# A change to a kernel

A Trainium2 kernel in raw Bass. Each change is traced through the code before it is run; then its result is given, and at the end why.

## The inputs

From the reference program:

~~~python
D_MODEL = 2048
BATCH = 1
SEQ = 256
DEPTH = 2
CHUNK = 64
N_EVEN = (DEPTH + 1) // 2
N_ODD = DEPTH // 2
DN_ALPHA = (2 * DEPTH) ** 0.25
DN_BETA = (8 * DEPTH) ** -0.25
LN_EPS = 1e-5
A_WIDTH = D_MODEL // 2
A_HEAD = 64
A_HEADS = A_WIDTH // A_HEAD
A_DECAY_LORA = 64
A_ICL_LORA = 64
A_GATE_LORA = 160
A_SIZES = (A_WIDTH, A_WIDTH, A_WIDTH, A_DECAY_LORA, A_ICL_LORA, A_GATE_LORA)
A_COLS = sum(A_SIZES)
A_GN_EPS = 64e-5
B_WIDTH = D_MODEL // 2
B_BLOCKS = 16
B_BLOCK = B_WIDTH // B_BLOCKS
B_CONV = 4
B_C = 8.0
B_COLS = 2 * B_WIDTH
EVEN_COLS = A_COLS + B_COLS
C_HEADS = 16
C_HEAD_DIM = 128
C_Q_RANK = 512
C_KV_RANK = 256
IDX_HEADS = 16
IDX_DIM = 64
TOPK_MAX = 256
Q_BLOCK = 128
ODD_SIZES = (C_Q_RANK, C_KV_RANK, IDX_DIM, IDX_HEADS)
ODD_COLS = sum(ODD_SIZES)
REL_BUCKETS = 32
REL_MAX_DIST = 128
D_FF = 5632
FFN_CONV = 3
PLE_DIM = 256
HEAD_DIM = 128
BLOCK = 128
WINDOW = 128
RMS_EPS = 1e-6
NEG_INF = -1e30
SWA_HEADS = 8
SWA_KV_HEADS = 2
MLA_HEADS = 4
MLA_V_DIM = 128
def setup_inputs(seed=0):
    out = dict(first_inputs(seed))
    for name, value in second_inputs(seed + 1).items():
        if name != "x":
            out[name + "_2"] = value
    return out
def setup_inputs(seed=0):
    import zlib
    import numpy as np
    out = dict(_drawn_inputs(seed))
    spreads = {}
    factors = {'rel_bias': 3.522,
     'ffn_conv_b': 5.077,
     'a_w2': 8.0,
     'a_a0': 6.912,
     'a_k_k': 8.0,
     'a_k_a': 8.0,
     'a_gn_g': 8.0,
     'a_gn_b': 8.0,
     'b_conv_b': 3.688,
     'b_b_r': 8.0,
     'b_b_i': 8.0,
     'c_q_norm': 8.0,
     'c_kv_norm': 8.0,
     'c_kidx_g': 8.0,
     'c_kidx_b': 8.0,
     'norm_g_2': 4.74,
     'swa_sink_2': 8.0,
     'mla_q_norm_2': 8.0,
     'mla_kv_norm_2': 8.0,
     'diff_subln_2': 8.0,
     'final_norm_2': 2.863}
    for name, (base, spread) in spreads.items():
        noise = np.random.default_rng([zlib.crc32(name.encode()), seed]).standard_normal(out[name].shape)
        drawn = base * np.exp(spread * noise) if base else spread * noise
        out[name] = __import__('jax').numpy.asarray(drawn.astype(out[name].dtype))
    for name, factor in factors.items():
        out[name] = (out[name] * factor).astype(out[name].dtype)
    return out
~~~

## The kernel

This version passes the check below. Parts that the changes do not touch are left out, as marked.

~~~python
from contextlib import ExitStack
import numpy as np
import concourse.bass as bass
from concourse import mybir
T = 256
P = 128
D = 2048
DT = D // P
DFF = 5632
FT = DFF // P
DEPTH = 2
ALPHA = float((2 * DEPTH) ** 0.25)
# ... lines 13 to 78 left out
def mixer_jobs():
# ... lines 80 to 162 left out
    return {key: j for j, key in enumerate(order)}
def build(nc, dram, out):
# ... lines 165 to 174 left out
    for name, n, _ in WEIGHTS:
        PIECE0[name], UNIT0[name], STEP0[name] = g, u, s
        if name in UNITS:
            units, per = UNITS[name]
            steps = 2 * n if name in SPLIT else max(n, units)
            if name in SPLIT:
                HALF0[name] = halves
                piece_done += [("w_lo", halves + 2 * (k + 1)) for k in range(n)]
# ... lines 183 to 195 left out
    with ctx:
        def sb(name, words):
            return ctx.enter_context(nc.sbuf_tensor(name, [P, words], F))
        ring = sb("ring", R3 * SLOT)
        vec = sb("vec", NVEC)
        mat = sb("mat", NMAT)
        omm = sb("omm", 27)
        omka = sb("omka", 8)
        spl = sb("spl", 6 * 8)
        relb = sb("relb", 16)
        posr = sb("posr", T)
        posc = sb("posc", 2)
        posi = ctx.enter_context(nc.sbuf_tensor("posi", [P, T + 2], mybir.dt.int32))
        small = sb("small", 64)
        pc = sb("pc", 8 * 4)
        sumbuf = sb("sumbuf", R3 * 2 * T)
        xtra = sb("xtra", 9 * T)
        FR = mybir.dt.float32r
        arena = nc.sbuf_base + (-nc.sbuf_base) % 32
        sb("arena", 2 * DT * T + SCR + 2 * T)
        X = DT * T
        def named(name, at_, width, dt=F):
            return nc.alloc_sbuf_tensor_at(name, [P, width], dt, offset=arena + 4 * at_)
        xa, xb, scr = named("xa", 0, X), named("xb", X, X), named("scr", 2 * X, SCR)
        xa_r, xb_r = named("xa_r", 0, X, FR), named("xb_r", X, X, FR)
        scr_r, spl_r = named("scr_r", 2 * X, 2 * HHW, FR), named("spl_r", 2 * X + SPL, 8192, FR)
        dsp_r = named("dsp_r", 2 * X + 2 * HHW, 4 * FC * P, FR)
        rstd = named("rstd", 2 * X + SCR, 2 * T)
        all_r = named("all_r", 0, 2 * X + SCR, FR)
        scrv = scr_r[:, :].rearrange("p (a t) -> p a t", t=T)
        allv = all_r[:, :].rearrange("p (a t) -> p a t", t=T)
        xav = xa[:, :].rearrange("p (a t) -> p a t", t=T)
        xbv = xb[:, :].rearrange("p (a t) -> p a t", t=T)
        bank = [ctx.enter_context(nc.psum_tensor(f"bank{i}", [P, 512], F)) for i in range(R3 + MB)]
        def tiles(at, n, t=T):
            return scr[:, at:at + n * t].rearrange("p (a t) -> p a t", t=t)
        def v(name, i=0, n=1):
            return vec[:, VCOL[name] + i:VCOL[name] + i + n]
        def m(name, w=128, at=0):
            return mat[:, MCOL[name] + at:MCOL[name] + at + w]
        def spread(ap, n, w=T):
            return ap.rearrange("p (a o) -> p a o", o=1).broadcast_to([P, n, w])
        def repeat(ap, n):
            return ap.rearrange("p (o w) -> p o w", o=1).broadcast_to([ap.shape[0], n, ap.shape[1]])
        names = ["g_done", "mb_done", "in_vec", "in_mat", "in_x", "first_hi", "first_lo", "in_p", "in_bias", "bias_out", "out_done",
                 "dve", "act", "setup", "x_ready", "mixed", "ln_sum", "ln_add", "ln_res", "pg_sig", "out_res", "ln_cent", "ln_sq", "ln_var", "ln_std",
                 "z_act", "z_dve", "xc_act", "xc_done", "up_act", "up_gelu", "up_h", "pg_m", "pg_act", "h_up", "lam_e",
                 "rg_sig", "rg_la", "rg_exp", "rg_a2", "rg_sqrt", "rg_gate",
                 "wa_tanh", "wa_sig", "xc_used", "kk_rec", "k_d", "kk_sq", "kk_sum", "kk_sqrt", "bon", "cum_l", "cum_e", "cum_d", "e_used",
                 "elem", "kb_tok", "tm", "mn", "nfin", "xq", "yq", "sq",
                 "gn_c", "gn_s", "gn_e", "gn_q", "gn_r", "zv_gate", "gate_g", "in_lg", "yb_hi", "yb_lo", "yb_done",
# ... lines 247 to 253 stand in the diff
        w_ready = [ctx.enter_context(nc.semaphore(f"w_ready{i}")) for i in range(R3)]
        bank_free = [ctx.enter_context(nc.semaphore(f"bank_free{i}")) for i in range(R3)]
        mb_free = [ctx.enter_context(nc.semaphore(f"mb_free{i}")) for i in range(MB)]
        block = ctx.enter_context(nc.Block())
        def slot_of(g):
            return ring[:, (g % R3) * SLOT:(g % R3 + 1) * SLOT]
        def wt(g, kt, cols):
            return slot_of(g)[:, 0:kt * cols].rearrange("p (k n) -> p k n", n=cols)
        def unit_bank(u):
            return bank[u % R3]
        def job_bank(j):
            return bank[R3 + j % MB]
        def job_free(j):
            return mb_free[j % MB]
        def freed(j):
            return j // MB + 2
        def rounds(eng, n, body):
            q, r = divmod(n, R3)
            if q < 2:
                q, r = 0, n
            if q:
                with eng.Fori(0, q) as i:
                    for k in range(R3):
                        body(k, i)
            for k in range(r):
                body(q * R3 + k, 0)
        def index(k, i, scale=1):
            return (i * (R3 * scale) + k * scale) if not isinstance(i, int) else k * scale
        def at(base, k, i, per):
            return base + k * per if isinstance(i, int) else i * (R3 * per) + (base + k * per)
        def steps_of(name):
            return 8 if name[:4] == "down" else 2
        def pick(ap, idx):
            return ap[:, idx:idx + 1] if isinstance(idx, int) else ap[:, ds(idx, 1)]
        def pick_tile(ap, idx, n=1):
            return ap[:, idx:idx + n, :] if isinstance(idx, int) else ap[:, ds(idx, n), :]
        Z = tiles(0, 27)
        ZR, ZK, ZV, WAG = Z[:, 0:8], Z[:, 8:16], Z[:, 16:24], Z[:, 24:27]
        GG = BM = tiles(6912, 8)
        KM = ZK
        GATE = tiles(8960, 8)
        RSIG, GAP = ZR, ZV
        SIGA, ISIG = xav[:, 0:8], xav[:, 8:16]
        CUM = ISIG
        XT = xtra[:, 0:8 * T].rearrange("p (a t) -> p a t", t=T)
        SIGW = xbv[:, 0:8]
        SE = sumbuf[:, 0:3 * T].rearrange("p (b t) -> p b t", t=T)
        KNB = sumbuf[:, 3 * T:5 * T]
        GNB = [sumbuf[:, (3 + n) * T:(4 + n) * T] for n in range(2)]
        LG = scr[:, SPL + 4096:SPL + 6144].rearrange("p (k n) -> p k n", n=P)
        VTOK = scr[:, 13056:15104].rearrange("p (t c) -> p t c", t=2)
        YT = tiles(15104, 16)
        XC = xbv[:, 0:8]
        KZ = xbv[:, 8:16]
# ... lines 308 to 329 left out
        KEEP = xav[:, 0:2]
# ... lines 331 to 336 left out
        CT = xav[:, 14:16]
# ... lines 338 to 359 left out
        SV, RV = xtra[:, 4 * T:5 * T], xtra[:, 5 * T:6 * T]
# ... lines 361 to 401 left out
        SOURCE = {"ea": xav, "eb": xav, "ec": xav, "up0": xav, "od_in": xbv, "up1": xbv, "in20": xbv, "in21": xbv, "ib0": xbv, "ib1": xbv}
        RHS = {name: (SOURCE[name], rtiles(all_r, hi), rtiles(all_r, lo)) for name, (hi, lo) in HI_LO.items()
               if name in SOURCE}
        RHS.update({"ev_out": (YT, rtiles(scr_r, 4864), rtiles(scr_r, 0)),
                    "pg0": (xav, rtiles(scr_r, 5632), rtiles(scr_r, 9728)),
                    "od_out": (QQ, rtiles(scr_r, 6144), rtiles(scr_r, 10240)),
                    "pg1": (xbv, rtiles(scr_r, 5632), rtiles(scr_r, 9728))})
# ... lines 409 to 446 left out
        @block.sync
        def _(sp):
# ... lines 449 to 536 left out
        @block.tensor
        def _(pe):
            mm = nc.tensor.matmul
            def product(name, n_units=None, k0=0, after=None, last_half=None):
                u0, n = UNIT0[name], R_SPLIT.index(name)
                _, rhi, rlo = RHS[name]
                tile_order = [4 * part + j for part in parts_of(name) for j in range(4)]
                def unit(k, i):
                    u = u0 + k
                    pe.wait_ge(bank_free[u % R3], i * 2 + (2 * (u // R3) + 2))
                    for half in range(2):
# ... lines 548 to 553 left out
                        pe.wait_ge(S["w_hi"], at(HALF0[name] + half + 1, k, i, 2))
# ... lines 555 to 558 left out
                        pe.wait_ge(S["w_lo"], at(HALF0[name] + half + 1, k, i, 2))
# ... lines 560 to 589 left out
            def wide_half(name, k, half, i, first=False, count=1):
                _, rhi, rlo = RHS[name]
# ... lines 592 to 595 left out
                pe.wait_ge(S["w_hi"], at(HALF0[name] + half + 1, k, i, 2))
                early = 12 if name[:4] == "out2" else DT
                def from_high(first_, last):
                    for kk in range(first_, last):
                        if kk % 4 == 0:
                            pe.wait_ge(S["r_hi"], 4 * R_SPLIT.index(name) + kk // 4 + 1)
                        mm(main, WHI[half][:, kk, :], rhi[:, kk, :], start=kk == 0, stop=False,
                           skip_group_check=True)
                def from_low(first_, last):
                    for kk in range(first_, last):
                        if kk % 4 == 0:
                            pe.wait_ge(S["r_lo"], 4 * R_SPLIT.index(name) + kk // 4 + 1)
# ... lines 608 to 619 left out
                pe.wait_ge(S["w_lo"], at(HALF0[name] + half + 1, k, i, 2))
# ... lines 621 to 626 left out
            def both_halves(name, high, low, units):
                n, first = R_SPLIT.index(name), HALF0[name]
                _, rhi, rlo = RHS[name]
# ... lines 630 to 632 left out
                pe.wait_ge(S["w_hi"], first + 2)
                pe.wait_ge(S["w_lo"], first + (2 if name in FIRST_SECOND_HALF else 1))
                def tiles_of(part):
                    return range(4 * part, 4 * part + 4)
                def high_high(half, part):
                    pe.wait_ge(S["r_hi"], 4 * n + part + 1)
                    for kk in tiles_of(part):
                        mm(high[half], whi[half][:, kk, :], rhi[:, kk, :], start=kk == 0, stop=False, skip_group_check=True)
                def low_high(half, part):
                    if half and not part:
                        pe.wait_ge(S["w_lo"], first + 2)
# ... lines 644 to 646 left out
                def high_low(half, part):
                    pe.wait_ge(S["r_lo"], 4 * n + part + 1)
# ... lines 649 to 690 left out
            def down(name, after, last_half):
                l = int(name[4])
                def unit(k):
                    for piece in range(4):
                        pe.wait_ge(S["hh_hi"], 6 * l + H_SPLIT[piece])
                        for half in range(2):
                            u = wide_unit(name, k, half)
                            b = unit_bank(u)
                            main, _ = sums(b, name)
# ... lines 700 to 704 left out
                            pe.wait_ge(S["w_hi"], ready)
# ... lines 706 to 708 left out
                            pe.wait_ge(S["w_lo"], ready)
# ... lines 710 to 716 left out
            def resident(name, k, u, pairs, stepper):
                pe.wait_ge(bank_free[u % R3], 2 * (u // R3) + 2)
                for half, terms in pairs:
                    for n, (lhsT, rhs) in enumerate(terms):
# ... lines 721 to 730 left out
            def acc(out, terms):
                for n, (lhsT, rhs) in enumerate(terms):
# ... lines 733 to 739 left out
            def norm_sums(n, name, x, res, k):
                mean, mu, var = [(f"ln{n}_{job}", 0) for job in ("mean", "mu", "var")]
# ... lines 742 to 745 left out
                if k == 6:
# ... lines 747 to 749 left out
                    for i in range(8, 12):
                        mm(b[:, 0:T], m("ones"), res[:, i, :], start=i == 8, stop=False, skip_group_check=True)
                if k == 7:
                    b = job_bank(JOB[var])
                    for i in range(14, 16):
                        pe.wait_ge(*evicted_tile(name, n, i))
                        one = mm(job_bank(JOB[mu])[:, 0:T], m("ones"), res[:, i, :], start=False, stop=i == 15,
# ... lines 757 to 759 left out
                        pe.wait_ge(S["ln_sq"], 7 * n + i - 8)
                        one = mm(b[:, 0:T], m("ones"), x[:, i, :], start=False, stop=i == 15, skip_group_check=True)
                    done(one)
            def earlier_sums(n, name, x, res):
                b = job_bank(JOB[(f"ln{n}_mu", 0)])
                pe.wait_ge(*evicted(name, n, 6))
                for i in range(12, 14):
                    mm(b[:, 0:T], m("ones"), res[:, i, :], start=False, stop=False, skip_group_check=True)
# ... lines 768 to 771 left out
            def ffn(l, x, res):
# ... lines 773 to 778 left out
                def after(k):
# ... lines 780 to 783 left out
                    norm_sums(2 * l + 1, f"down{l}", x, res, k)
                down(f"down{l}", after, lambda: earlier_sums(2 * l + 1, f"down{l}", x, res))
# ... lines 786 to 788 left out
            def first_piece():
                _, rhi, _ = RHS["ea"]
# ... lines 791 to 795 left out
                for q in range(4):
                    pe.wait_ge(S["r_hi"], 4 * n + q + 1)
                    pe.wait_ge(S["r_lo"], 4 * n + q + 1)
                    for half in range(2):
                        main, _ = sums(banks[half], "ea")
                        if q < 3:
                            pe.wait_ge(S["first_hi"], 2 * q + half + 1)
                        else:
                            pe.wait_ge(S["w_hi"], half + 1)
# ... lines 805 to 809 left out
                        else:
                            pe.wait_ge(S["w_lo"], half + 1)
# ... lines 812 to 817 left out
            for p in range(EV_HALVES):
# ... lines 819 to 832 left out
                if 20 <= p < 24:
# ... lines 834 to 838 left out
                    sides = [(open_job((key, k)), slice(64 * j, 64 * j + 64)) for j, key in enumerate(("lw", "la"))]
# ... lines 840 to 904 left out
            _, ev_hi, ev_lo = RHS["ev_out"]
            def second_half(unit, tile, part):
# ... lines 907 to 910 left out
                pe.wait_ge(S["r_lo"], 4 * EVN + part + 1)
# ... lines 912 to 918 left out
            def first_half(unit):
                outs = [unit_bank(EV0 + unit)[:, tile * T:(tile + 1) * T] for tile in range(2)]
                count = HALF0["ev_out"] + 2 * unit + 1
                for tile in range(2):
                    pe.wait_ge(S["w_hi"], count + tile)
                    for j in range(8):
                        if j % 4 == 0:
                            pe.wait_ge(S["r_hi"], 4 * EVN + 3 + j // 4)
                        mm(outs[tile], WHI[unit][:, 8 * tile + j, :], ev_hi[:, j, :], start=False, stop=False,
                           skip_group_check=True)
                    pe.wait_ge(S["w_lo"], count + tile)
# ... lines 930 to 932 left out
                for tile in range(2):
                    for j in range(8):
                        if j % 4 == 0:
                            pe.wait_ge(S["r_lo"], 4 * EVN + 3 + j // 4)
# ... lines 937 to 946 left out
            def pairs(tt, q):
                for kind, (left, which) in enumerate(((BM, 0), (BM, 1), (KM, 0), (KM, 1))):
# ... lines 949 to 1008 left out
            def from_state(c):
                _, ch = rows_of(c)
# ... lines 1011 to 1018 left out
            def solve(c):
                _, ch = rows_of(c)
# ... lines 1021 to 1108 left out
            def ev_after(k):
                norm_sums(0, "ev_out", xav, xbv, k)
# ... lines 1111 to 1113 left out
            product("ev_out", k0=2, after=ev_after, last_half=lambda: earlier_sums(0, "ev_out", xav, xbv))
            ffn(0, xav, xbv)
# ... lines 1116 to 1186 left out
            for t in range(16 + 4):
# ... lines 1188 to 1200 left out
                if 0 <= t - 2 < 16:
# ... lines 1202 to 1204 left out
                    for n, src in enumerate((0, P, 2 * P)):
# ... lines 1206 to 1223 left out
            product("od_out", after=lambda k: norm_sums(2, "od_out", xbv, xav, k),
                    last_half=lambda: earlier_sums(2, "od_out", xbv, xav))
            ffn(1, xbv, xav)
            for l in range(2):
# ... lines 1228 to 1297 left out
                pe.wait_ge(S["rope_done"], l + 1)
                for s in range(SLOTS):
# ... lines 1300 to 1308 left out
                    if transposed(e):
                        pe.wait_ge(S["t_p"], 20 * l + e + 1)
# ... lines 1311 to 1332 left out
                    if s in DN_SLOTS:
                        j = DN_SLOTS.index(s)
                        pe.wait_ge(S["d_sq"], 2 * l + j + 1)
# ... lines 1336 to 1339 left out
        @block.scalar
        def _(act):
# ... lines 1342 to 1345 left out
            def rhs(name, first=0, last=4):
                src, hi, _ = RHS[name]
                for part in parts_of(name)[first:last]:
# ... lines 1349 to 1351 left out
                    A(hi[:, sl, :], src[:, sl, :], ACT.Copy).then_inc(S["r_hi"], 1)
            def fresh(name, k):
# ... lines 1354 to 1358 left out
                src = xbv if name == "pg0" else xav
                for i in range(2 * k, 2 * k + 2):
# ... lines 1361 to 1364 left out
                    if i % 4 == 3:
                        one.then_inc(S["r_hi"], 1)
# ... lines 1367 to 1371 left out
            def split(name, k, i, per=1, which=(0, 1), count=1, steps=None):
                g = PIECE0[name] + k
                high, _, kt = halves_of(name)
# ... lines 1375 to 1378 left out
                for half in which:
                    if k or not isinstance(i, int):
                        act.wait_ge(S["g_done"], steps or value(STEP0[name] - 1 + half))
                    elif HALF0[name]:
# ... lines 1383 to 1385 left out
                        act.wait_ge(S["w_lo"], HALF0[name] - (0 if mixed else 1 - half))
                    A(high[half], w[:, :, half * P:(half + 1) * P], ACT.Copy).then_inc(S["w_hi"], count)
            def split_ahead(name):
                g = PIECE0[name]
                act.wait_ge(w_ready[g % R3], 16 * (g // R3 + 1))
                A(first_weights(name, 1)[0], wt(g, DT, 2 * P)[:, :, P:2 * P], ACT.Copy).then_inc(S["w_hi"], 1)
            def rounded(l, c):
                act.wait_ge(S["up_h"], FT * l + HCUT[c + 1] + R3)
                A(low_part(c), hidden_part(HH, c), ACT.Copy).then_inc(S["hh_r"], 1)
            def high_in_place(l, c):
                act.wait_ge(S["hh_lo"], 6 * l + c + 1)
                A(hidden_part(HHI, c), hidden_part(HH, c), ACT.Copy).then_inc(S["hh_hi"], 1)
            def down(l):
                name = f"down{l}"
                for piece, parts in enumerate(((2,), (3, 4), (5,), ())):
# ... lines 1401 to 1417 left out
            def lows(name, k, half, i, dst, count=1):
                b = unit_bank(wide_unit(name, k, half))
                act.wait_ge(S["g_done"], at(STEP0[name] + half + 1, k, i, 2))
                A(dst, sums(b, name)[1], ACT.Copy).then_inc(S["low_act"], count)
# ... lines 1422 to 1439 left out
            def normed(name, n, x, res):
# ... lines 1441 to 1450 left out
                def square(first, last):
                    A(x[:, first:last, :], res[:, first:last, :], ACT.Square).then_inc(S["ln_sq"], 1)
# ... lines 1453 to 1457 left out
                def high(part):
                    for i in range(4 * part, min(4 * part + 4, 14)):
                        if i % 4 == 0 or i == 2:
                            act.wait_ge(S["ln_y"], 5 * n + (i // 2 + 1 if i < 4 else part + 2))
                        A(x[:, i, :], x[:, i, :], ACT.Identity, bias=v(bias, DT * l + i), scale=v(gain, DT * l + i))\
                            .then_inc(S["x_act"], 1)
                    act.wait_ge(S["x_act"], 14 * n + min(4 * part + 4, 14))
                    if part == 3:
                        act.wait_ge(S["x_two"], 2 * n + 2)
                    sl = slice(4 * part, 4 * part + 4)
                    A(RHS[nxt][1][:, sl, :], x[:, sl, :], ACT.Copy).then_inc(S["r_hi"], 1)
# ... lines 1469 to 1500 left out
            def ffn(l, x):
# ... lines 1502 to 1528 left out
                normed(f"down{l}", 2 * l + 1, x, xbv if l == 0 else xav)
# ... lines 1530 to 1556 left out
            for q in range(4):
# ... lines 1558 to 1561 left out
                for half in range(2):
                    A(WHI[half][:, part, :], w_first[:, part, half * P:(half + 1) * P], ACT.Copy)\
                        .then_inc(S["first_hi"] if q < 3 else S["w_hi"], 1)
# ... lines 1565 to 1597 left out
            for p in range(EV_HALVES + 1):
# ... lines 1599 to 1632 left out
                if p == 29:
                    for i in range(8):
                        A(KZ[:, i, :], ZK[:, i, :], ACT.Copy, scale=v("kk", i)).then_inc(S["kk_r"], 1)
# ... lines 1636 to 1638 left out
                if p == 33:
# ... lines 1640 to 1642 left out
                    for i in range(8):
                        A(ZV[:, i, :], SIGA[:, i, :], ACT.Identity, bias=omka[:, i:i + 1], scale=v("ka", i))\
                            .then_inc(S["k_a"], 1)
# ... lines 1646 to 1671 left out
            def first_half(unit):
                w = wt(PIECE0["ev_out"] + unit, DT, 2 * P)
                act.wait_ge(S["yb_done"], unit + 1)
                for tile in range(2):
                    A(WHI[unit][:, 8 * tile:8 * tile + 8, :], w[:, 0:8, tile * P:(tile + 1) * P], ACT.Copy)\
                        .then_inc(S["w_hi"], 1)
# ... lines 1678 to 1753 left out
            normed("ev_out", 0, xav, xbv)
            ffn(0, xav)
# ... lines 1756 to 1823 left out
            normed("od_out", 2, xbv, xav)
            ffn(1, xbv)
# ... lines 1826 to 1828 left out
            for l in range(2):
# ... lines 1830 to 1847 left out
                if l == 0:
                    act.wait_ge(S["rope_r"], 1)
                    A(RS, RS, ACT.Sin).then_inc(S["sincos"], 1)
                    A(RC, RC, ACT.Sin).then_inc(S["sincos"], 1)
                    act.wait_ge(S["dl_s"], 1)
                    A(small[:, 40:44], small[:, 40:44], ACT.Exp).then_inc(S["dl_e"], 1)
# ... lines 1854 to 1870 left out
                for s in range(SLOTS):
# ... lines 1872 to 1884 left out
                        rhs(f"out2{l}", 2, 3)
                        split(f"out2{l}", 0, 0, 1, (0,))
                        act.wait_ge(S["g2_act"], 16 * l + s - GATE_SLOT - 1)
                        lows(later, k + 1, 0, 0, SU[:, (s + 1) % 3, 0, :])
                    e = s - 1
                    if transposed(e):
                        key = (f"PT{l}", e)
                        b = job_wait(key)
                        seq = e if e < 12 else 12 + (e - 12) // 2
                        prev = seq - 2
                        if prev >= 0:
                            act.wait_ge(S["mb_done"], JOB[(f"O{l}", prev if prev < 12 else 13 + 2 * (prev - 12))] + 1)
                        A(PT2[:, (e if e < 12 else e // 2) % 2].rearrange("p s t -> p (s t)"), b[:, :], ACT.Copy)\
                            .then_inc(job_free(JOB[key]), 1)
                    if s < 20:
                        t, b3 = s, 8 * (s % 3)
                        sc = 128 ** -0.5 if t < 8 else (192 ** -0.5 if t < 12 else 0.125)
                        act.wait_ge(S["t_max"], 20 * l + t + 1)
                        src = P2[:, t % 3] if not 8 <= t < 12 else \
                            job_bank(JOB[(f"L{l}", t)])[:, :].rearrange("p (q t) -> p q t", q=2)
                        for q in range(2):
                            A(P2[:, t % 3, q, :], src[:, q, :], ACT.Exp, bias=small[:, b3 + 2 + q:b3 + 3 + q],
                              scale=float(sc), accum_out=small[:, b3 + 4 + q:b3 + 5 + q]).then_inc(S["t_exp"], 1)
                        if t < 8:
                            A(small[:, b3 + 6:b3 + 8], small[:, b3 + 2:b3 + 4], ACT.Exp, bias=v("sink", 8 * l + t))\
                                .then_inc(S["t_exp"], 1)
                    e = s - 2
                    if transposed(e):
                        key = (f"O{l}", e)
                        b = job_wait(key)
                        A(Y2[:, e, :] if e < 12 else OD[:, (e - 12) // 2, :], b[:, 0:T], ACT.Copy)\
                            .then_inc(job_free(JOB[key]), 1)
                    if s == 12:
                        to_tokens(1, 26)
                        to_tokens(2, 28)
                    if s + 1 in DN_SLOTS:
                        j = DN_SLOTS.index(s + 1)
                        key = JOB[(f"O{l}", 15 + 4 * j)]
                        act.wait_ge(job_free(key), freed(key))
                        A(PR[:, 8 + 2 * j:10 + 2 * j, :], OD[:, 2 * j:2 * j + 2, :], ACT.Square).then_inc(S["d_sq"], 1)
                    if s - 1 in DN_SLOTS:
                        j = DN_SLOTS.index(s - 1)
                        key = JOB[(f"dn{l}", j)]
                        act.wait_ge(job_free(key), freed(key))
                        A(RN[:, 2 * j:2 * j + 2, :], RN[:, 2 * j:2 * j + 2, :], ACT.Sqrt).then_inc(S["d_q"], 1)
                    if s >= GATE_SLOT:
                        act.wait_ge(S["scaled"], 46 * l + 46 - SLOTS + s + 1)
                        A(G2[:, s % 3, :], SU[:, s % 3, 0, :], ACT.Tanh, scale=0.5).then_inc(S["g2_sig"], 1)
                    if s in (17, 21):
                        rhs(f"out2{l}", (s - 17) // 4, (s - 17) // 4 + 1)
                rhs(f"out2{l}", 3)
# ... lines 1936 to 1941 stand in the diff
            chain = [0]
            def link(ins):
                chain[0] += 1
                ins.then_inc(S["dve"], 1)
                ve.wait_ge(S["dve"], chain[0])
            def linked(ins, sem, value):
                ins.then_inc(sem, 1)
                ve.wait_ge(sem, value)
            def tt(out, a, b, op):
                return V.tensor_tensor(out, a, b, op)
            def ts(out, a, s1, s2=None, op0=ALU.mult, op1=ALU.bypass):
                return V.tensor_scalar(out, a, s1, s2, op0, op1) if s2 is not None else V.tensor_scalar(out, a, s1, None, op0)
            def stt(out, a, s, b, op0=ALU.mult, op1=ALU.add):
                return V.scalar_tensor_tensor(out=out, in0=a, scalar=s, in1=b, op0=op0, op1=op1)
            def unit_wait(name, k, i):
                ve.wait_ge(S["g_done"], at(STEP0[name] + steps_of(name), k, i, steps_of(name)))
            def rhs(name, first=0, last=4):
                src, hi, lo = RHS[name]
                n = R_SPLIT.index(name)
                for j, part in list(enumerate(parts_of(name)))[first:last]:
                    sl = slice(4 * part, 4 * part + 4)
                    ve.wait_ge(S["r_hi"], 4 * n + j + 1)
                    tt(lo[:, sl, :], src[:, sl, :], hi[:, sl, :].bitcast(F), ALU.subtract).then_inc(S["r_lo"], 1)
            def fresh_low(name, k):
                nxt, n = FOLLOWS[name]
                if n is None:
                    if k % 2:
                        rhs(nxt, k // 2, k // 2 + 1)
                    return
                ve.wait_ge(S["h_sq"], 8 * n + k + 1)
                if 0 < k < 7:
                    linked(tt(squares(0), squares(0), squares(k), ALU.add), S["h_used"], 6 * n + k)
                for i in range(2 * k, 2 * k + 2):
                    if nxt:
                        _, hi, lo = RHS[nxt]
                        one = stt(lo[:, i, :], xav[:, i, :], v("ng", 16 * n + i), hi[:, i, :].bitcast(F), ALU.mult, ALU.subtract)
                        if i % 4 == 3:
                            one.then_inc(S["r_lo"], 1)
                    else:
                        one = ts(xbv[:, i, :], xav[:, i, :], v("fn", i))
                        if i % 4 == 3:
                            one.then_inc(S["x_gain"], 1)
            def streamed(name, low_sum, unit):
                nxt = FOLLOWS[name][0]
                for k in range(8):
                    if k:
                        fresh_low(name, k - 1)
                    for half in range(2):
                        if k < 7:
                            split(name, k + 1, 0, 1, (half,))
# ... lines 1992 to 1998 left out
            def split(name, k, i, per=1, which=(0, 1), count=1):
# ... lines 2000 to 2002 left out
                for half in which:
                    first = HALF0[name] + half + 1 + 2 * k + (k == 0 and name in FIRST_SECOND_HALF)
                    ve.wait_ge(S["w_hi"], first if isinstance(i, int) else i * (2 * R3 * per) + first)
                    tt(low[half], w[:, :, half * P:(half + 1) * P], high[half].bitcast(F), ALU.subtract)\
                        .then_inc(S["w_lo"], count)
            def split_ahead(name):
                high, low = first_weights(name, 1)
                ve.wait_ge(S["w_hi"], HALF0[name] + 1)
                tt(low, wt(PIECE0[name], DT, 2 * P)[:, :, P:2 * P], high.bitcast(F), ALU.subtract).then_inc(S["w_lo"], 1)
# ... lines 2012 to 2021 left out
            def add_low(name, k, half, i, dst):
                u = wide_unit(name, k, half)
                ve.wait_ge(S["low_act"], at(LOW0[name] + half + 1, k, i, 2))
# ... lines 2025 to 2027 left out
            def add_both(name, k, half, dst, x, scale, sem):
# ... lines 2029 to 2037 left out
                ve.engine_nop().then_inc(sem, 1)
# ... lines 2039 to 2054 left out
            for b in range(R3):
                ve.engine_nop().then_inc(bank_free[b], 2)
            for b in range(MB):
                ve.engine_nop().then_inc(mb_free[b], 1)
            w_first = wt(0, DT, 2 * P)
            for q in range(4):
                part = slice(4 * q, 4 * q + 4)
                rhs("ea", q, q + 1)
                for half in range(2):
                    if q < 3:
                        ve.wait_ge(S["first_hi"], 2 * q + half + 1)
                    else:
                        ve.wait_ge(S["w_hi"], half + 1)
                    tt(WLO[half][:, part, :], w_first[:, part, half * P:(half + 1) * P], WHI[half][:, part, :].bitcast(F),
                       ALU.subtract).then_inc(S["first_lo"] if q < 3 else S["w_lo"], 1)
            ve.engine_nop().then_inc(S["up_h"], R3)
            ve.engine_nop().then_inc(S["pg_act"], R3)
            def setup():
# ... lines 2073 to 2075 left out
                ve.engine_nop().then_inc(S["setup"], 1)
# ... lines 2077 to 2084 left out
            def shift(p):
# ... lines 2086 to 2089 left out
                elif p % 2 == 0:
# ... lines 2091 to 2094 left out
                    ve.engine_nop().then_inc(S["xc_done"], 1)
# ... lines 2096 to 2114 left out
            for p in range(EV_HALVES + 1):
# ... lines 2116 to 2140 left out
                if p == 30:
# ... lines 2142 to 2144 left out
                    ve.engine_nop().then_inc(S["kk_sum"], 1)
# ... lines 2146 to 2158 left out
                if p == 34:
                    tt(SIGW, CUM, SIGW, ALU.subtract).then_inc(S["cum_l"], 1)
                if p == 35:
                    ve.wait_ge(S["k_a"], 8)
                    ve.wait_ge(S["kk_r"], 8)
# ... lines 2164 to 2189 left out
            ve.engine_nop().then_inc(bank_free[u % R3], 2)
# ... lines 2191 to 2205 left out
            def group_norm_mean(n):
# ... lines 2207 to 2215 left out
                ve.engine_nop().then_inc(S["gn_c"], 1)
            def group_norm_var(n):
# ... lines 2218 to 2220 left out
                ve.engine_nop().then_inc(job_free(JOB[key]), 1)
# ... lines 2222 to 2243 left out
            def second_half(unit, tile):
# ... lines 2245 to 2247 left out
                tt(WLO[unit][:, part, :], w[:, 8:16, tile * P:(tile + 1) * P], WHI[unit][:, part, :].bitcast(F),
                   ALU.subtract).then_inc(S["yb_lo"], 1)
            def first_half(unit):
                w = wt(PIECE0["ev_out"] + unit, DT, 2 * P)
                for tile in range(2):
                    part = slice(8 * tile, 8 * tile + 8)
                    ve.wait_ge(S["w_hi"], HALF0["ev_out"] + 2 * unit + tile + 1)
                    tt(WLO[unit][:, part, :], w[:, 0:8, tile * P:(tile + 1) * P], WHI[unit][:, part, :].bitcast(F),
                       ALU.subtract).then_inc(S["w_lo"], 1)
# ... lines 2257 to 2267 left out
            def level(tt_, lv):
                for g in range(4):
                    if lv == 0:
# ... lines 2271 to 2276 left out
                        ve.engine_nop().then_inc(job_free(JOB[key]), 1)
                    elif lv < 5:
# ... lines 2279 to 2282 left out
                        ve.engine_nop().then_inc(job_free(JOB[key]), 1)
                    else:
# ... lines 2285 to 2288 left out
                        ve.engine_nop().then_inc(job_free(JOB[key]), 1)
                    if lv < 5:
                        level_mask(tt_, lv + 1, g)
            def from_state(c):
                ch = slice(64 * (c % 2), 64 * (c % 2) + 64)
                for part in range(2):
# ... lines 2295 to 2299 left out
                    ve.engine_nop().then_inc(job_free(JOB[key]), 1)
# ... lines 2301 to 2364 left out
            def low_hidden(l, c):
                ve.wait_ge(S["hh_r"], 6 * l + c + 1)
                tt(low_part(c), hidden_part(HH, c), low_part(c).bitcast(F), ALU.subtract).then_inc(S["hh_lo"], 1)
            def residual(name, x, dst):
# ... lines 2369 to 2373 left out
                ve.engine_nop().then_inc(S["x_ready"], 1)
            def normed(name, n, x, res):
                down_, nxt = name[:4] == "down", LN_NEXT[n]
                if down_:
                    for piece, parts in enumerate(((2,), (3, 4), (5,), ())):
# ... lines 2379 to 2392 left out
                def evict(k):
                    u = UNIT0[name] + k
                    pair_ = slice(2 * k, 2 * k + 2)
                    if k > 4:
                        link(stt(x[:, pair_, :], x[:, pair_, :], ALPHA, repeat(SV, 2), ALU.mult, ALU.subtract))
                    if name != "ev_out":
                        for half in range(2):
# ... lines 2400 to 2402 left out
                            add_both(name, k, half, res[:, tile, :], x[:, tile, :], None if k > 4 else ALPHA, S["ln_res"])
# ... lines 2404 to 2406 left out
                    if k == 7:
                        for half in range(2):
                            tile, u = 2 * k + half, UNIT0[name] + k + half
                            ve.wait_ge(S["g_done"], STEP0[name] + 2 * k + half + 1)
                            tt(res[:, tile, :], x[:, tile, :], unit_bank(u)[:, 0:T], ALU.add).then_inc(bank_free[u % R3], 2)
                            if half == 0:
                                split(nxt, 0, 0, 1, (0,))
                        return
                    unit_wait(name, k, 0)
                    made = unit_bank(u)[:, :].rearrange("p (a t) -> p a t", a=2)
                    if k > 4:
                        tt(res[:, pair_, :], x[:, pair_, :], made, ALU.add).then_inc(bank_free[u % R3], 2)
                    else:
                        stt(res[:, pair_, :], x[:, pair_, :], ALPHA, made).then_inc(bank_free[u % R3], 2)
                def add_squares(first, n_tiles):
                    return tt(x[:, 0:n_tiles, :], x[:, 0:n_tiles, :], x[:, first:first + n_tiles, :], ALU.add)
                for k in range(8):
                    if k < 7:
                        if not down_:
                            ahead(k, 0)
                    else:
                        link(add_squares(2, 2))
                        ve.wait_ge(S["ln_sq"], 7 * n + 5)
                        linked(add_squares(12, 2), S["ln_add"], n + 1)
                        if not down_:
                            split_ahead(nxt)
                    evict(k)
                    if 1 <= k <= 3:
                        ve.wait_ge(*evicted(name, n, k))
                        one = tt(x[:, 0:2, :], (res if k == 1 else x)[:, 0:2, :], res[:, 2 * k:2 * k + 2, :], ALU.add)
                        if k < 3:
                            link(one)
                        else:
                            one.then_inc(S["ln_sum"], 1)
                    if k == 4:
                        key = (f"ln{n}_mean", 0)
                        b = job_wait(key)
                        linked(ts(SV, b[:, 0:T], 2.0 / D), job_free(JOB[key]), freed(JOB[key]))
                        ve.wait_ge(*evicted(name, n, 4))
                        for first, last in ((0, 4), (4, 8), (8, 10)):
                            tt(res[:, first:last, :], res[:, first:last, :], repeat(SV, last - first), ALU.subtract)\
                                .then_inc(S["ln_cent"], 1)
                    if k == 5:
                        ve.wait_ge(S["ln_sq"], 7 * n + 2)
                        link(add_squares(4, 4))
                    if k == 6:
                        ve.wait_ge(S["ln_sq"], 7 * n + 4)
                        link(add_squares(8, 4))
                    if k < 7:
                        ahead(k, 1)
                if down_:
                    split(nxt, 0, 0, 1, (0,))
                key = (f"ln{n}_mu", 0)
# ... lines 2460 to 2465 stand in the diff
                ve.engine_nop().then_inc(job_free(JOB[key]), 1)
                def cent(first, last):
                    sl = slice(first, last)
                    link(tt(res[:, sl, :], res[:, sl, :], repeat(SV, last - first), ALU.subtract))
                def scaled(first, last):
# ... lines 2471 to 2480 stand in the diff
                if down_:
                    split(nxt, 0, 0, 1, (1,))
                rhs(nxt, 0, 1)
# ... lines 2484 to 2490 stand in the diff
                    ts(x[:, i, :], x[:, i, :], v(gain, DT * (n // 2) + i), v(bias, DT * (n // 2) + i), ALU.mult, ALU.add)\
                        .then_inc(S["x_two"], 1)
                rhs(nxt, 2, 4)
                ve.engine_nop().then_inc(S["x_ready"], 1)
            def ffn(l, x, res):
                name = f"up{l}"
                def head(k, half, i):
                    add_low(name, k, half, i, SU[:, k % R3, half, :])
                def unit(k, i):
                    gu = GU[:, k % R3]
                    col = 2 * FT * l
                    ve.wait_ge(S["up_act"], at(2 * FT * l + 2, k, i, 2))
                    for tap in (1, 2):
                        for half in range(2):
                            w = pick(v(f"cw{2 - tap}", col + FT * half, FT), index(k, i))
                            stt(gu[:, half, tap:T], SU[:, k % R3, half, 0:T - tap], w, gu[:, half, tap:T])\
                                .then_inc(S["h_up"], 1)
                            ve.wait_ge(S["h_up"], at(4 * FT * l + 2 * (tap - 1) + half + 1, k, i, 4))
                    ve.wait_ge(S["up_gelu"], at(l * FT + 1, k, i, 1))
                    tt(pick_tile(HH, index(k, i)), gu[:, 0:1, :], gu[:, 1:2, :], ALU.mult).then_inc(S["up_h"], 1)
                walk_wide(name, FT - 3, head, unit)
                low_hidden(l, 0)
                walk_wide(name, 1, head, unit, FT - 3)
                low_hidden(l, 1)
                walk_wide(name, 1, head, unit, FT - 2)
                for half in range(2):
                    head(FT - 1, half, 0)
                split(f"down{l}", 0, 0, 4, (0,))
                unit(FT - 1, 0)
                normed(f"down{l}", 2 * l + 1, x, res)
                for un in range(UNIT0[f"pp{l}"] + 5, UNIT0[f"pp{l}"] + 8):
                    ve.wait_ge(bank_free[un % R3], 2 * (un // R3) + 4)
                def low_sum(k, half):
                    add_low(f"pg{l}", k, half, 0, SU[:, k % R3, half, :])
                def gate(k, i=0):
                    ve.wait_ge(S["pg_sig"], 8 * l + k + 1)
                    sg = SG[:, k % R3, :].rearrange("p (a t) -> p a t", a=2)
                    idx = index(k, i, 2)
                    tt(sg, sg, pick_tile(PP, idx, 2), ALU.mult).then_inc(S["pg_m"], 1)
                    ve.wait_ge(S["pg_m"], at(8 * l + 1, k, i, 1))
                    tt(pick_tile(res, idx, 2), pick_tile(x, idx, 2), sg, ALU.add).then_inc(S["pg_act"], 1)
                streamed(f"pg{l}", low_sum, gate)
                ve.wait_ge(S["pg_act"], 8 * (l + 1) + R3)
                ve.engine_nop().then_inc(S["x_ready"], 1)
            ve.wait_ge(S["in_x"], 16)
            normed("ev_out", 0, xav, xbv)
            ffn(0, xav, xbv)
            for p in range(8):
                k, half = p // 2, p % 2
                if k < 3:
                    split("od_in", k + 1, 0, 1, (half,))
                if p == 5:
                    b = job_wait(("bv", 0))
                    linked(V.tensor_copy(BV[0:16, :], b[0:16, 0:384]), S["bv_w"], 1)
                    ve.engine_nop().then_inc(job_free(JOB[("bv", 0)]), 1)
                if p == 6:
                    b = job_wait(("dq", 0))
                    linked(ts(rstd[:, 0:T], b[:, 0:T], 1.0 / 512, 1e-6, ALU.mult, ALU.add), S["c_e"], 1)
                    ve.engine_nop().then_inc(job_free(JOB[("dq", 0)]), 1)
# ... lines 2550 to 2552 left out
                    ve.engine_nop().then_inc(job_free(JOB[("dkm", 0)]), 1)
# ... lines 2554 to 2559 left out
                if p == 7:
                    b = job_wait(("dkv", 0))
                    linked(ts(SQC[:, 7, :], b[:, 0:T], 1.0 / 64, 1e-5, ALU.mult, ALU.add), S["k_e"], 1)
                    ve.engine_nop().then_inc(job_free(JOB[("dkv", 0)]), 1)
                    b = job_wait(("wt", 0))
                    link(ts(WT, b[:, 0:T].rearrange("p (q n) -> p q n", q=2)[:, :, 0:16], 0.25))
                    ve.engine_nop().then_inc(job_free(JOB[("wt", 0)]), 1)
# ... lines 2567 to 2571 left out
            for k in range(4):
# ... lines 2573 to 2576 left out
                if k == 0:
                    b = job_wait(("dc", 0))
                    linked(ts(rstd[:, T:2 * T], b[:, 0:T], 1.0 / 256, 1e-6, ALU.mult, ALU.add), S["c_e"], 2)
                    ve.engine_nop().then_inc(job_free(JOB[("dc", 0)]), 1)
# ... lines 2581 to 2589 left out
            for qt in range(2):
# ... lines 2591 to 2607 left out
                link(ve.engine_nop())
# ... lines 2609 to 2615 left out
            for t in range(16 + 5):
                if t < 16:
# ... lines 2618 to 2627 left out
                    ve.engine_nop().then_inc(job_free(JOB[("L", t)]), 1)
# ... lines 2629 to 2651 left out
            normed("od_out", 2, xbv, xav)
            ffn(1, xbv, xav)
            ve.wait_ge(S["x_ready"], 6)
            ang, turns, half_pi = ANG[:, 0:T], ANG[:, T:2 * T], ANG[:, 2 * T:3 * T]
            def distances():
                V.tensor_copy(posr[:, :], posi[:, 0:T])
                link(V.tensor_copy(posc[:, :], posi[:, T:T + 2]))
                for q in range(2):
                    link(ts(DIST[:, q, :], posr[:, :], posc[:, q:q + 1], None, ALU.subtract))
# ... lines 2661 to 2673 left out
            def angles_of_cosine():
# ... lines 2675 to 2678 left out
                ve.engine_nop().then_inc(S["rope_r"], 1)
                dl = v("dlam", 0, 512).rearrange("p (n x d) -> p n x d", n=4, x=2)
                link(tt(ANG[:, 0:T].rearrange("p (n d) -> p n d", n=4), dl[:, :, 0, :], dl[:, :, 1, :], ALU.mult))
                linked(V.reduce_sum(small[:, 40:44], ANG[:, 0:T].rearrange("p (n d) -> p n d", n=4), axis=AX.X),
                       S["dl_s"], 1)
            def lambdas():
                ve.wait_ge(S["dl_e"], 1)
                for l in range(2):
                    init = 0.8 - 0.6 * float(np.exp(-0.3 * l))
                    link(tt(small[:, 44 + l:45 + l], small[:, 41 + 2 * l:42 + 2 * l], small[:, 40 + 2 * l:41 + 2 * l],
                            ALU.subtract))
                    link(ts(small[:, 44 + l:45 + l], small[:, 44 + l:45 + l], -init, None, ALU.add))
                ve.wait_ge(S["sincos"], 2)
                link(ts(RS, RS, v("rsign")))
            def rms(n):
# ... lines 2694 to 2696 left out
                ve.engine_nop().then_inc(job_free(JOB[key]), 1)
                ve.wait_ge(S["h_std"], n + 1)
                link(V.reciprocal(RX, RX))
            for l in range(2):
# ... lines 2701 to 2722 left out
                ve.engine_nop().then_inc(job_free(JOB[key]), 1)
# ... lines 2724 to 2745 left out
                V.memset(PR[64:128, 17, :], 0.0).then_inc(S["rope_done"], 1)
                pieces(later, 1, SLOT_PIECE, f"out2{l}")
                init = 0.8 - 0.6 * float(np.exp(-0.3 * l))
                def gate(s):
                    e = s - GATE_SLOT
                    ve.wait_ge(S["g2_sig"], 16 * l + e + 1)
# ... lines 2752 to 2758 left out
                for s in range(SLOTS):
                    k, half = SLOT_PIECE + s // 2, s % 2
                    t, b3 = s, 8 * (s % 3)
                    if t < 20:
# ... lines 2763 to 2780 left out
                        ts(small[:, b3 + 2:b3 + 4], small[:, b3:b3 + 2], float(-scale)).then_inc(S["t_max"], 1)
# ... lines 2782 to 2787 left out
                    if s - 2 in DN_SLOTS:
                        j = DN_SLOTS.index(s - 2)
                        rn, od = RN[:, 2 * j:2 * j + 2, :], OD[:, 2 * j:2 * j + 2, :]
                        ve.wait_ge(S["d_q"], 2 * l + j + 1)
# ... lines 2792 to 2806 left out
                    if t < 20:
                        ve.wait_ge(S["t_exp"], 48 * l + (3 * t + 3 if t < 8 else 24 + 2 * (t - 8) + 2))
                        if 8 <= t < 12:
                            ve.engine_nop().then_inc(job_free(JOB[(f"L{l}", t)]), 1)
# ... lines 2811 to 2821 left out
                        linked(one, S["t_p"], 20 * l + t + 1)
# ... lines 2823 to 2827 left out
                residual(f"out2{l}", xav, xav)
            rms(2)
            for part in range(4):
                sl = slice(4 * part, 4 * part + 4)
                ve.wait_ge(S["x_gain"], part + 1)
                tt(xbv[:, sl, :], xbv[:, sl, :], repeat(RX, 4), ALU.mult).then_inc(S["h_ready"], 1)
# ... lines 2834 to 2871 left out
def _layout(a):
# ... lines 2873 to 2886 left out
    for n, w in enumerate((a["b_w_r"][0], a["b_w_i"][0])):
# ... lines 2888 to 2943 left out
    d["vec"] = np.ascontiguousarray(np.concatenate([part[name] for name, _ in VECS], 1))
# ... lines 2945 to 2964 left out
~~~

## The check

Each version is built for the chip and then run in the instruction-level simulator with its race detector on. The run must end, and the outputs must be finite and agree with the reference within bounds. A version can fail by a data race, a semaphore race, a deadlock, NaN or inf, wrong values, a read of memory that it has not written, or a refusal by the build. The simulator fills memory that was never written with NaN and refuses most reads of bytes that still belong to an earlier tile. The race detector takes semaphore waits and drains, with what follows from them, as order. Queue order serves between TensorE's matmuls and transposes, except in the row-tile case below; on another engine it does not order a compute instruction's write after an earlier compute instruction's read, whatever the distance. It also counts as data races, when nothing orders them, two engines on one PSUM bank and 32-partition quadrant, reads included; two matmuls from different row tiles of one tiling mode into one bank and quadrant; and two Pool instructions in which different Q7 cores both read or both write the same 16 partitions, the cores being counted from each operand's start partition. A wait on an engine's compute instruction covers its earlier compute instructions. Most reads of SBUF or PSUM bytes last written under another tensor's name are refused, padding included.

## Change 1, to the kernel above

~~~diff
--- before.py
+++ after.py
@@ -247,7 +247,7 @@
                  "c_sq", "c_e", "c_q", "c_n", "k_c", "k_s", "k_e", "k_q", "k_n", "relu", "bv_w",
                  "at_max", "at_exp", "at_p", "ol",
                  "h_sq", "h_used", "x_gain", "scaled", "h_var", "h_std", "h_ready", "g2_act", "m_sq", "m_e", "m_q", "m_n",
-                 "ln_y", "x_act", "x_two", "low_act", "g2_sig", "w_hi", "w_lo", "r_hi", "r_lo", "hh_r", "hh_lo", "hh_hi", "kk_n", "k_a", "kk_r", "rope_r", "sincos", "rope_done", "t_max", "t_exp", "t_p", "d_sq", "d_q", "dl_e", "dl_s"]
+                 "ln_y", "x_act", "x_two", "ln_shift", "ln_last", "low_act", "g2_sig", "w_hi", "w_lo", "r_hi", "r_lo", "hh_r", "hh_lo", "hh_hi", "kk_n", "k_a", "kk_r", "rope_r", "sincos", "rope_done", "t_max", "t_exp", "t_p", "d_sq", "d_q", "dl_e", "dl_s"]
         S = {n: ctx.enter_context(nc.semaphore(n)) for n in names}
         x_part = [ctx.enter_context(nc.semaphore(f"x_part{i}")) for i in range(4)]
         w_part = [ctx.enter_context(nc.semaphore(f"w_part{i}")) for i in range(3)]
@@ -1936,6 +1936,14 @@
                 split(f"out2{l}", 0, 0, 1, (1,))
                 streamed(f"out2{l}", lambda k, half: None, lambda k: None)
             rms(2)
+        @block.gpsimd
+        def _(pool):
+            def centre_last(n, res):
+                pool.wait_ge(S["ln_shift"], n + 1)
+                for tile in range(12, 16):
+                    nc.gpsimd.tensor_tensor(res[:, tile, :], res[:, tile, :], SV, ALU.subtract).then_inc(S["ln_last"], 1)
+            for n, res in enumerate((xbv, xbv, xav, xav)):
+                centre_last(n, res)
         @block.vector
         def _(ve):
             V = nc.vector
@@ -2460,6 +2468,7 @@
                 b = job_wait(key)
                 linked(ts(SV, b[:, 0:T], 1.0 / D), job_free(JOB[key]), freed(JOB[key]))
                 link(stt(RV, SV, -1.0, SV, ALU.mult, ALU.mult))
+                ve.engine_nop().then_inc(S["ln_shift"], 1)
                 key = (f"ln{n}_var", 0)
                 b = job_wait(key)
                 linked(stt(RV, b[:, 0:T], 1.0 / D, RV, ALU.mult, ALU.add), S["ln_var"], n + 1)
@@ -2471,10 +2480,11 @@
                     sl = slice(first, last)
                     tt(x[:, sl, :], res[:, sl, :], repeat(RV, last - first), ALU.mult).then_inc(S["ln_y"], 1)
                 gain, bias = (("ln1_g", "ln1_b"), ("ln2_g", "ln2_b"))[n % 2]
-                cent(0, 4)
+                cent(0, 2)
                 ve.wait_ge(S["ln_std"], n + 1)
                 link(V.reciprocal(RV, RV))
                 scaled(0, 2)
+                cent(2, 4)
                 scaled(2, 4)
                 cent(4, 8)
                 scaled(4, 8)
@@ -2484,7 +2494,7 @@
                 cent(8, 12)
                 scaled(8, 12)
                 rhs(nxt, 1, 2)
-                cent(12, 16)
+                ve.wait_ge(S["ln_last"], 4 * n + 4)
                 scaled(12, 16)
                 ve.wait_ge(S["ln_y"], 5 * n + 5)
                 for i in range(14, 16):
~~~

### Trace

1. The diff, hunk by hunk.
- Names list: two new semaphores, `ln_shift` and `ln_last`.
- New `@block.gpsimd` body: for n = 0..3 with `res` = xbv, xbv, xav, xav, it waits `ln_shift >= n + 1`, then runs four in-place subtracts of `SV` from `res[:, 12..15, :]`, each incrementing `ln_last`.
- `normed` on the vector engine: an `engine_nop` increments `ln_shift` after the RV product and before the wait for the `ln{n}_var` job.
- `cent(0, 4)` becomes `cent(0, 2)`, with `cent(2, 4)` placed after `scaled(0, 2)`.
- `cent(12, 16)` is replaced by a wait `ln_last >= 4 * n + 4`.

2. Semaphore counts. Pool gives 4 `ln_last` increments per norm: n = 0 reaches 4, n = 1 reaches 8, n = 3 reaches 16, and vector waits for 4, 8, 12, 16. `ln_shift` has one increment per norm (1, 2, 3, 4), and the next comes only after vector has passed `ln_last >= 4n + 4`, which needs Pool to have passed `ln_shift >= n + 1`. Each semaphore has a single incrementing engine and no clear is printed. The counts agree, and no cycle appears: Pool needs only the vector nop, which precedes the vector wait for Pool.

3. Buffer list. The vector calls are `normed("ev_out", 0, xav, xbv)`, `normed(f"down{l}", 2 * l + 1, x, xbv if l == 0 else xav)` on the scalar side with matching `ffn(0, xav, xbv)`, then `normed("od_out", 2, xbv, xav)` and `ffn(1, xbv, xav)`. `res` is therefore xbv, xbv, xav, xav, as in the Pool tuple.

4. Operand legality. `res[:, tile, :]` is [128, 256] fp32 in SBUF. `SV = xtra[:, 4 * T:5 * T]` is [128, 256] fp32 in SBUF. No PSUM operand reaches Pool, as the Trainium skill (PSUM page) requires. Each core handles its own 16 partitions, and the four instructions touch different tiles, all read from vector's writes and not from another Pool write. This closes.

5. Does Pool see a finished `SV`? `linked(ts(SV, ...), job_free(...), freed(...))` makes vector wait for the write; then `link(stt(RV, SV, ...))` is waited for, and the nop follows. The `ln_shift` wait covers both. The next write of `SV` comes after vector waits for `ln_last`, so the Pool reads are finished. This closes.

6. Reordered `cent(2, 4)`. `cent(0, 2)` is linked, then `ln_std` is waited for and `RV` becomes its reciprocal. `scaled(0, 2)` reads res tiles 0 and 1 and writes x; `cent(2, 4)` touches only res tiles 2 and 3 and reads `SV`, which `RV` does not overlap. It is linked before `scaled(2, 4)`. Each tile gets centred before it is scaled, and the `ln_y` counts stay at one per `scaled`. This closes.

7. Who last wrote res tiles 12 to 15 before Pool? Vector's `evict(6)` and `evict(7)`. Take n = 0, "ev_out", tile 15: `tt(res[:, tile, :], x[:, tile, :], unit_bank(u)[:, 0:T], ALU.add)` with half = 1. The mu job contains a matmul over `res[:, 15, :]` that waits `evicted_tile(name, n, 15)`, and vector waits for the mu job before forming `SV`. Writer and Pool are ordered.

8. Who else reads those tiles? Tensor reads them for the mu sum: tiles 12 and 13 in `earlier_sums`, 14 and 15 in `norm_sums` at k = 7, the last with `stop=i == 15`. The mu completion covers these reads. Scalar reads them too: `square` is `A(x[:, first:last, :], res[:, first:last, :], ACT.Square).then_inc(S["ln_sq"], 1)`.

9. Is the scalar read of tile 15 over before Pool writes tile 15? The tensor side waits `pe.wait_ge(S["ln_sq"], 7 * n + i - 8)` for i = 14 and 15, so at n = 0 the squares of tiles 14 and 15 are `ln_sq` counts 6 and 7. Those waits guard matmuls into the var bank `b`, reading `x[:, i, :]`. Count 7 is therefore known to vector only through the var job.

10. In the version before the change, `cent(12, 16)` stood after `b = job_wait(key)` for `ln{n}_var`, whose last matmul needs count 7. There the square of tile 15 precedes the subtraction. In the new version the `ln_shift` nop stands before that `job_wait`, and Pool waits for nothing else.

11. Can the mu job itself imply count 7? The mu matmul of tile 15 is written ahead of the `ln_sq` wait with i = 15. Lines 757 to 759 are left out between them. Whether they close one loop and open another or both matmuls share one loop, the tile-15 mu matmul is issued before that wait. In the shared-loop reading it follows the count-6 wait of tile 14, but still not count 7. Its completion thus carries no knowledge of the tile-15 square.

12. Can vector know it by another wait? At k = 7 vector waits `ln_sq >= 7 * n + 5`, which is 5 at n = 0, two short. The split at k = 7 waits `w_hi`, but for "ev_out" it runs at half == 0, before tile 15 is even evicted; the square of tile 15 needs that eviction, so no scalar instruction waited for there can come after it. `evict` then returns, with no `ahead` at k = 7, and `if down_:` is false. What remains is `job_wait` of mu, the two chained vector operations and the nop. None orders the square.

13. Trip at n = 0 by time: vector evicts tile 15; scalar starts a Square that reads `res[:, 15, :]`, and tensor runs the mu matmul. Mu ends, vector makes `SV` and `RV`, the nop fires, Pool subtracts from tiles 12, 13, 14, 15. Pool's fourth instruction usually comes later than the Square, so values may come out right, but no semaphore path joins the Square (a read by scalar) to Pool's write of the same bytes. The Trainium skill (architecture overview) describes the engines as parallel processors that synchronize only through semaphores.

14. Weighing. Counts, shapes and `SV` hold. The unordered pair, scalar's Square read of `res[:, 15, :]` against Pool's in-place write, exists at n = 0 on any schedule, and the detector takes only waits and drains as order here. Wrong values would need the late Square to lose, which is possible but less certain. The forecast is a data race, met in the first norm.

Verdict before the run: it fails with a data race (chance of passing: 5 in 100).

### Result

The version failed with a data race.

~~~text
RaceCondition: Single-core race (core 0)
WRITE(xb_50) without proper synchronization with prior op READ(xb_50) which is Activation instruction #335, but this WRITE is only synchronized with Activation instructions through #334.
Prior Instruction I-17949 : ACT Activation wait:S[bank_free1]>=38 out=[dt.float32@xa_49_set+3840:[[4096, 128], [1, 256]]] in=[dt.float32@xb_50_set+3840:[[4096, 128], [1, 256]], 0, 1, 0] func=ActivationFunctionType.Square  update:S[ln_sq]++1
Current Instruction I-20760 :  PL TensorTensor out=[dt.float32@xb_50_set+3840:[[4096, 128], [1, 256]]] in=[dt.float32@xb_50_set+3840:[[4096, 128], [1, 256]], dt.float32@xtra_set+1024:[[2304, 128], [1, 256]]] op=AluOpType.subtract  update:S[ln_last]++1
~~~

## Trying a fix

Steps 9 to 12 found this fault. I-17949, Activation #335, is the Square reading `res[:, 15, :]` (offset 3840 = 15 * 256), `ln_sq` count 7; I-20760 is Pool's fourth subtract. Pool knows only #334, so `centre_last` itself must wait for `7 * n + 7`.

~~~diff
--- before.py
+++ after.py
@@ -1941,4 +1941,5 @@
             def centre_last(n, res):
                 pool.wait_ge(S["ln_shift"], n + 1)
+                pool.wait_ge(S["ln_sq"], 7 * n + 7)
                 for tile in range(12, 16):
                     nc.gpsimd.tensor_tensor(res[:, tile, :], res[:, tile, :], SV, ALU.subtract).then_inc(S["ln_last"], 1)
~~~

Count `7 * n + 7` is the last Square of norm n, so every scalar read of tiles 12 to 15 precedes Pool's writes in all four norms. That Square needs nothing from Pool, so no cycle arises. Later `ln_sq` increments come from the same engine, in the next norm, after vector has passed `ln_last`. The `ln_shift` signal still precedes vector's wait for the var job. What remains is a hidden reader or alias in left-out lines, which looks unlikely. Chance of passing: 90 in 100.

The patched version passed the check.

The run confirms that waiting for count `7 * n + 7` removes the reported race and that no second fault shows; the patched version was not run on a chip. The patch cures the fault and keeps the change. Pool's subtracts of tiles 12 to 14 now also wait for the square of tile 15. The wait in `centre_last` is not the only possible mend, as the try's "must" suggests: by the printed code the `ln_shift` nop could instead stand after the `job_wait` for `ln{n}_var`, whose last matmul needs that square; this was not run. That this count ends each norm's squares rests partly on left-out lines.

## Why change 1 failed

A write by another engine needs a semaphore path from the earlier read; the check states this by taking only waits and drains as order here. Before the change, `cent(12, 16)` stood after `job_wait` for `ln{n}_var`, whose last matmul needs the square of tile 15, so that wait protected the bytes.

The Trainium skill's architecture overview says that engines synchronize only through semaphores and that unsynchronized access is a real hazard, so a chip could square already centred values.

The trace in hindsight. The forecast was right. Steps 9 to 12 decided it. Step 9 is false in "known to vector only through the var job": later waits carry it too, such as the `r_hi` waits from `rhs(nxt, 0, 1)` on, which are for Activation copies that follow the square in Activation's order. They come after the nop, so the finding stands. Step 11 rested on left-out lines, and said so, covering both readings. The result settles that the mu job does not cover tile 15's square. The patched version passed with the counts of step 2, the `SV` order of step 5 and the reordering of step 6 unchanged.

To carry over. When an in-place write moves to another engine and is released by an earlier signal, list every reader of those bytes and check that the new signal, or another wait before the write, carries each reader's completion, including order formerly gained from a wait that now stands after the signal.
